# A change to a kernel

A Trainium2 kernel in raw Bass. Each change is traced through the code before it is run; then its result is given, and at the end why.

## The inputs

From the reference program:

~~~python
D_MODEL = 1024
BATCH = 1
SEQ = 256
DEPTH = 4
N_MIXERS = 3
HEAD_DIM = 64
RMS_EPS = 1e-6
SWA_Q_HEADS = D_MODEL // HEAD_DIM
SWA_KV_HEADS = SWA_Q_HEADS // 4
SWA_WINDOW = 128
ROPE_THETA = 150000.0
GLA_HEADS = 4
GLA_DK = D_MODEL // 2
GLA_DV = D_MODEL
GLA_RANK = 16
GLA_TAU = 16.0
GLA_CHUNK = 64
FOX_HEADS = D_MODEL // HEAD_DIM
FOX_BLOCK = 128
D_FF = -(-8 * D_MODEL // (3 * 256)) * 256
DEPTH_2 = 1
MIX_WIDTH = D_MODEL
WIDTH_A = MIX_WIDTH // 2
WIDTH_B = MIX_WIDTH - WIDTH_A
N_HEADS_A = WIDTH_A // HEAD_DIM
DIFF_V_DIM = 2 * HEAD_DIM
N_HEADS_B = WIDTH_B // DIFF_V_DIM
DILATED_PATTERNS = ((128, 1), (512, 4), (2048, 16))
D_FF_2 = 2816
CONV_WIDTH = 3
NUM_BUCKETS = 32
MAX_DISTANCE = 2048
N_BIAS_HEADS = N_HEADS_A + N_HEADS_B
Q_BLOCK = 128
EPS = 1e-6
NEG = -1e30
PROJ_WIDTH = 3 * WIDTH_A + 2 * N_HEADS_B * 2 * HEAD_DIM + WIDTH_B
_drawn_inputs = setup_inputs
def setup_inputs(seed=0):
    out = dict(first_inputs(seed))
    for name, value in second_inputs(seed + 1).items():
        if name != "x":
            out[name + "_2"] = value
    return out
def setup_inputs(seed=0):
    import zlib
    import numpy as np
    out = dict(_drawn_inputs(seed))
    spreads = {}
    factors = {'swa_sinks': 8.0,
     'gla_b_gate': 5.493,
     'gla_head_norm': 4.97,
     'q_norm_a_2': 8.0,
     'k_norm_a_2': 8.0,
     'q_norm_b_2': 6.807,
     'k_norm_b_2': 6.977,
     'lambda_q1_2': 3.159,
     'lambda_k1_2': 2.955,
     'lambda_q2_2': 16.102,
     'lambda_k2_2': 13.156,
     'conv_b_2': 5.098}
    for name, (base, spread) in spreads.items():
        noise = np.random.default_rng([zlib.crc32(name.encode()), seed]).standard_normal(out[name].shape)
        drawn = base * np.exp(spread * noise) if base else spread * noise
        out[name] = __import__('jax').numpy.asarray(drawn.astype(out[name].dtype))
    for name, factor in factors.items():
        out[name] = (out[name] * factor).astype(out[name].dtype)
    return out
~~~

## The kernel

This version passes the check below. Parts that the changes do not touch are left out, as marked.

~~~python
from contextlib import ExitStack
import itertools
import math
import numpy as np
import concourse.bass as bass
from concourse import mybir
F32 = mybir.dt.float32
F32R = mybir.dt.float32r
BF16 = mybir.dt.bfloat16
ACT = mybir.ActivationFunctionType
ALU = mybir.AluOpType
AXX = mybir.AxisListType.X
P = 128
D = 1024
S = 256
C = D // P
FF = 2816
STEPS = FF // 256
UC = 256
UNIT = 2048
RAW = 6
CV = 3
ADA_UNITS = 12
EPS = 1e-6
# ... lines 25 to 30 left out
LAMBDA_INIT = 0.8 - 0.6 * math.exp(0.0)
# ... lines 32 to 45 left out
CST_AT, CST_N = columns([("ones", P), ("ident", P), ("cos", S), ("sin", S), ("perm", P),
# ... lines 47 to 50 left out
CST_NOW = CST_AT["masks"] + 3 * P
# ... lines 52 to 68 left out
        self.final_norm = None
# ... lines 70 to 89 left out
def program(nc, weights, ada, c_in, x_in, cst_in, par_in, w16_in, onehot_in, rows, scratch, out, kinds=KINDS):
    plan = Plan(kinds)
# ... lines 92 to 94 left out
    with ctx:
        def sb(name, shape, dt=F32):
            return ctx.enter_context(nc.sbuf_tensor(name, shape, dt))
        def sem(name):
            return ctx.enter_context(nc.semaphore(name))
        raw = sb("raw", [P, RAW, UNIT])
        whi = sb("whi", [P, CV, UNIT], F32R)
        wlo = sb("wlo", [P, CV, UNIT], F32R)
        adar = sb("adar", [P, 2, UNIT])
        acc = sb("acc", [P, 2, 512])
        X = sb("X", [P, C, S])
        XN = sb("XN", [P, C, S])
        hhi = sb("hhi", [P, C, S], F32R)
        hlo = sb("hlo", [P, C, S], F32R)
        QT = sb("QT", [P, 8, S])
        KT = sb("KT", [P, 8, S])
        SCR = sb("SCR", [P, 6, 512])
        ahi = sb("ahi", [P, 2, 512], F32R)
        alo = sb("alo", [P, 2, 512], F32R)
        CST = sb("CST", [P, CST_N])
# ... lines 115 to 117 left out
        RB = sb("RB", [P, 2, S])
        MOD = sb("MOD", [P, 48 * len(kinds)])
        AFF = sb("AFF", [P, 2, C])
# ... lines 121 to 128 left out
        epsb, epsd, sublns, eps2 = (eps_both[:, i:i + 1] for i in range(4))
        FW = eps_both[:, 4:4 + C]
        nsink = sb("nsink", [P, 32])
        lam = sb("lam", [P, 8])
        EL = RB[:, 0, 0:16]
        zeros = sb("zeros", [16, P], BF16)
# ... lines 135 to 140 stand in the diff
        DIFF = acc[:, 0, :]
        XR, XR_LOG = acc[:, 1, 0:S], acc[:, 1, S:2 * S]
        IB = [0, 1, 4, 5]
        flat_scr = SCR[:].rearrange("p a b -> p (a b)")
        LC = flat_scr[0:16, 0:3 * S].rearrange("p (a b) -> p a b", a=3)
        LCK = alo[:, 1, S:2 * S]
        ALOW = adar[0:16, 1, 1024:1024 + S]
        def cst(name, n, a=0):
            return CST[:, CST_AT[name] + a:CST_AT[name] + a + n]
# ... lines 150 to 155 left out
        def bc(ap, n):
            return ap.unsqueeze(1).to_broadcast([P, n, ap.shape[1]])
        par_in_s, cst_in_s, x_in_s = sem("par_loaded"), sem("cst_loaded"), sem("x_loaded")
        w16_in_s, oh_in_s = sem("w16_loaded"), sem("onehot_loaded")
        cst2_in_s = sem("cst_first_layer_loaded")
# ... lines 161 to 163 left out
        ada_in = [sem(f"ada_loaded{i}") for i in range(2)]
        ada_early = [sem(f"ada_early_loaded{i}") for i in range(4)]
        ada_first = [sem(f"ada_first_layer_loaded{i}") for i in range(2)]
        hi_done, lo_done, pe_unit = sem("hi_split"), sem("lo_split"), sem("unit_multiplied")
        a_turned = sem("act_product_turned")
        y_part, y_copied, y_done = sem("down_rows_summed"), sem("down_rows_copied"), sem("down_bank_done")
        lo_first = sem("second_unit_low_half_first_chunks")
# ... lines 171 to 177 stand in the diff
        t_x, t_sq, t_sum, t_r = (sem("first_tokens_updated"), sem("first_tokens_squares"),
                                 sem("first_tokens_sums"), sem("first_tokens_roots"))
        t_h, t_hi, t_lo = sem("first_tokens_scaled"), sem("first_tokens_hi"), sem("first_tokens_lo")
        x_ready, aff_s = sem("x_updated"), sem("norm_affine")
        bank_read = sem("projection_read")
        aux_in, aux_pe, aux_roots, aux_done = sem("aux_squares"), sem("aux_product"), sem("aux_roots"), sem("aux_done")
# ... lines 184 to 195 left out
        vec_link, act_link = sem("vec_link"), sem("act_link")
        pro_act, pro_vec, pro_pe = sem("prologue_act"), sem("prologue_vec"), sem("prologue_pe")
        rel_ready = sem("bias_table_ready")
        rel_act, rel_vec, rel_pe = sem("bias_rows_copied"), sem("bias_table_low"), sem("bias_rows_ready")
        bias_out, bias_spread = sem("bias_stored"), sem("bias_repeated")
        bias_in = [sem(f"bias_loaded{i}") for i in range(2)]
        bias_add = sem("bias_counted")
# ... lines 203 to 208 stand in the diff
        def adds_to(n):
            return sum({"ffn": 3, "out": 5, "scaled": 3}.get(plan.place[m], 0) for m in range(n))
        def row_banks(s_):
            return PS[:, 2 * (s_ % 2):2 * (s_ % 2) + 2, :]
        def turned_bank(s_):
            return bank[2 * (s_ % 2)]
        def down_rows(t, h):
            return bank[4 + 2 * h + t]
        def down_copy(t, h):
            return SCR[:, (0, 1, 4, 5)[2 * h + t], :]
# ... lines 219 to 291 left out
        GV = (["z", "ls"] + [f"scan{h}" for h in range(4)] + ["dq", "dqc", "qe", "dk", "kd", "qf"]
# ... lines 293 to 295 left out
        GA = (["alow", "abs", "eneg", "ln1p", "el", "eb", "eq", "ek", "ef1", "ef0", "ef3", "ef2", "sq0", "sq1", "ln0", "rt0", "ln1", "rt1"]
              + ["sq2", "sq3", "silu0", "ln2", "rt2", "ln3", "rt3", "silu1"])
        GP = (["alow", "gate", "kt0", "kt1", "at1", "at0", "at3"] + [f"up{c}{h}" for h in range(4) for c in (0, 1)] + ["at2"]
# ... lines 299 to 317 left out
        def step(engine, name, ins):
            names, done = {"act": (GA, g_act), "vec": (GV, g_vec), "pe": (GP, g_pe)}[engine]
            assert names[step_of[engine]] == name
            step_of[engine] += 1
            ins.then_inc(done, 1)
        def gla_act(act, hi, read, root_set):
# ... lines 324 to 326 left out
            def silu(b):
                act.preload_act_table(ACT.Silu)
                act.wait_ge(bank_read, reads[kinds.index("gla"), 9 + 2 * b])
# ... lines 330 to 343 left out
            def out_hi(h):
                for e in range(2):
                    act.wait_ge(g_vec, gv[f"og{h}{e}"])
                    act.activation(mixed("gla", 2 * h + e)[0], G_GATED[h % 2][:, S * e:S * e + S], ACT.Copy).then_inc(o_hi, 1)
# ... lines 348 to 351 left out
            act.wait_ge(ada_mod, LOOP_ADA[kinds.index("gla")])
# ... lines 353 to 356 left out
            act.activation(onehot, acc[0:32, 1, :], ACT.Copy).then_inc(rel_ready, 1)
            act.activation(relhi[:], par("rel", 12)[0:32], ACT.Copy).then_inc(rel_ready, 1)
# ... lines 359 to 361 left out
            act.activation(acc[0:12, 0, :], bank[4][0:12, :], ACT.Copy).then_inc(rel_act, 1)
# ... lines 363 to 515 left out
        def gla_pe(pe, narrow, unit, idle_products):
# ... lines 517 to 584 left out
            pe.wait_ge(bank_read, reads[kinds.index("gla"), 7])
# ... lines 586 to 600 left out
        def _(sp):
            def load_unit(u, add=0, more=0):
                s_ = u % RAW
                loop = not isinstance(add, int)
                src = weights[bass.ds(sp.snap(u + more) if loop else u, 1)].rearrange("a p n -> p (a n)")
                if u >= RAW:
                    v = u - RAW
                    if v in WHOLE:
                        need = v + 1 + 6 * add
                        sp.wait_ge(pe_unit, sp.snap(need) if loop else need)
                    else:
                        need = splits(v) + 6 * add
                        sp.wait_ge(lo_done, sp.snap(need) if loop else need)
                if loop:
                    sp.nop()
                sp.dma_start(raw[:, s_, :], src).then_inc(raw_in[s_], 16)
            def load_ada(a, chunks=(0, 1)):
                loop = not isinstance(a, int)
                for h in chunks:
                    src = ada[bass.ds(sp.snap(2 * a + h) if loop else 2 * a + h, 1)].rearrange("a p n -> p (a n)")
                    if loop or a:
                        need = 4 * (a - 1) + 2 * (h + 1)
                        sp.wait_ge(ada_dot, sp.snap(need) if loop else need)
                    if loop:
                        sp.nop()
# ... lines 626 to 650 stand in the diff
                    if l and i in (3, 8, 11) and (i == 3 or len(mixer_ada(l)) == 3):
                        load_ada(mixer_ada(l)[(3, 8, 11).index(i)])
                f = plan.uffn[l]
                for u in range(plan.uout[l], f):
                    load_unit(u)
                load_unit(f)
                if l == 0:
                    sp.dma_start(CST[:, CST_NOW:], cst_in[:, CST_NOW:]).then_inc(rest_in_s, 16)
                    sp.dma_start(PAR[:, PAR_NOW:], par_in[:, PAR_NOW:]).then_inc(rest_in_s, 16)
                load_unit(f + 1)
                if more_b2(l):
                    sp.wait_ge(ada_dot, 4 * ADA_UNITS * (l + 1))
                    sp.dma_start(CB[:], bass.AP(tensor=c_in.tensor, offset=D, ap=[[0, P], [1, D]])).then_inc(c_in_s, 16)
                more = l + 1 < L
                a0 = LOOP_ADA[l]
                if kind == "gla":
                    sp.wait_ge(g_vec, len(GV))
                with sp.Fori(0, 5) as i:
                    for st in range(2):
                        for j in range(3):
                            load_unit(f + 2 + 3 * st + j, add=i, more=6 * i)
                        if more:
                            load_ada(a0 + 2 * i + st)
                load_unit(f + FFN_UNITS - 1)
                if more:
                    load_unit(plan.uin[l + 1])
                    load_unit(plan.uin[l + 1] + 1)
                    load_ada(a0 + 10, (0,))
                    load_unit(plan.uin[l + 1] + 2)
                    load_ada(a0 + 10, (1,))
            load_unit(U - 1)
            blocks = ((0, 2), (2, 4), (4, 6), (6, 7), (7, 8))
            for a, b in blocks:
                sp.wait_ge(x_ready, 8 * (plan.norms - 1) + b)
                sp.dma_start(out[:, a:b, :], X[:, a:b, :]).then_inc(out_s, 16)
            sp.wait_ge(out_s, 16 * len(blocks))
        @block.gpsimd
        def _(pool):
            for l, kind in enumerate(kinds):
# ... lines 690 to 699 left out
                if kind == "b2":
                    def bias_load(p):
                        if p == 0:
                            pool.wait_ge(bias_spread, 16)
                            pool.wait_ge(ada_dot, 4 * ADA_UNITS * L)
# ... lines 705 to 709 left out
                        for qt in range(2):
                            src = bass.AP(tensor=scratch.tensor, offset=h0 * P * 512 + P - 1 + P * (1 - qt),
                                          ap=[[511, P], [P * 512, nh], [1, S]])
                            dst = adar[:, p % 2, :].rearrange("p (h t s) -> p h t s", h=4, t=2)[:, 0:nh, qt, :]
                            pool.dma_start(dst, src).then_inc(bias_in[p % 2], 16)
# ... lines 715 to 719 left out
                def normalise(p):
# ... lines 721 to 723 left out
                    if kind == "b2":
                        t = t.rearrange("p h (q s) -> p (h q) s", q=2)
                        pool.tensor_tensor(t, t, rd.unsqueeze(2).to_broadcast([P, 4, S]), ALU.mult).then_inc(p_norm, 1)
                    else:
                        (a, b), (c, d) = segments(kind)
                        pool.tensor_tensor(t[:, :, a:b], t[:, :, a:b], rd[:, 0:2].unsqueeze(2).to_broadcast([P, 2, b - a]), ALU.mult)
                        pool.tensor_tensor(t[:, :, c:d], t[:, :, c:d], rd[:, 2:4].unsqueeze(2).to_broadcast([P, 2, d - c]), ALU.mult).then_inc(p_norm, 1)
                def first_ada(a, h):
                    pool.wait_ge(ada_dot, 4 * (a - 1) + 2 * (h + 1))
                    pool.dma_start(adar[:, h, :], ada[bass.ds(2 * a + h, 1)].rearrange("a p n -> p (a n)")).then_inc(ada_first[h], 16)
# ... lines 734 to 744 left out
                if kind == "b2":
# ... lines 746 to 748 left out
                    for k in range(C):
                        pool.tensor_tensor(X[:, k, :], X[:, k, :], XR, ALU.mult).then_inc(x_rooted, 1)
                    for k in range(C):
                        pool.wait_ge(x_rooted, k + 1)
                        pool.tensor_scalar(X[:, k, :], X[:, k, :], par("gain", 1, 8 * plan.final_norm + k), None, ALU.mult).then_inc(x_ready, 1)
# ... lines 754 to 762 left out
        def _(act):
            n_link = [0]
            def link(ins):
                n_link[0] += 1
                ins.then_inc(act_link, 1)
                act.wait_ge(act_link, n_link[0])
            def hi(u, add=0):
                act.wait_ge(raw_in[u % RAW], 16 * (u // RAW + 1) + 16 * add)
                if u >= CV:
                    if isinstance(add, int):
                        if slot_user(u) >= 0:
                            act.wait_ge(pe_unit, slot_user(u) + 1)
                    else:
                        act.wait_ge(pe_unit, u - CV + 1 + 6 * add)
                act.activation(whi[:, u % CV, :], raw[:, u % RAW, :], ACT.Copy).then_inc(hi_done, 1)
# ... lines 778 to 782 left out
            def squares(n, group):
                k, w = SQUARES[group]
                if n == 0:
                    act.wait_ge(x_in_s, 16)
# ... lines 787 to 793 left out
                act.activation(XN[:, k:k + w, :], X[:, k:k + w, :], ACT.Square).then_inc(norm_sq, 1)
            def norm_roots(n):
# ... lines 796 to 798 left out
                root(RB[:, 0, :], RB[:, 1, :], bank[3][:, 0:S], D, eps2 if n == plan.final_norm else epsb).then_inc(norm_r, 1)
            def final_squares(n):
                act.wait_ge(norm_lo, C * (plan.split_norm(n) + 1))
                for k in range(0, C, 2):
                    act.activation(XN[:, k:k + 2, :], X[:, k:k + 2, :], ACT.Square).then_inc(norm_sq, 1 if k < C - 2 else 2)
# ... lines 804 to 806 left out
            def norm_by_tokens(n, l):
                def high(k, h):
                    act.wait_ge(norm_h if h else t_h, C * plan.split_norm(n) + k + 1 if h else C * l + k + 1)
                    act.activation(hhi[:, k, tokens(h)], XN[:, k, tokens(h)], ACT.Identity, bias=MOD[:, 48 * l + 24 + k:48 * l + 25 + k]).then_inc(norm_hi if h else t_hi, 1)
                def roots(h):
                    act.wait_ge(norm_sum if h else t_sum, n + 1 if h else l + 1)
                    root(RB[:, 0, tokens(h)], RB[:, 1, tokens(h)], sum_bank(h), D).then_inc(norm_r if h else t_r, 1)
                squares(n, 3)
                act.wait_ge(t_x, l + 1)
                act.activation(XN[:, C - 1, tokens(0)], X[:, C - 1, tokens(0)], ACT.Square).then_inc(t_sq, 1)
                act.wait_ge(x_ready, 8 * n)
                act.activation(XN[:, C - 1, tokens(1)], X[:, C - 1, tokens(1)], ACT.Square).then_inc(norm_sq, 1)
# ... lines 819 to 824 left out
                    high(k, 1)
            def norm(n, l=None, which=0):
                if which and by_tokens(l):
                    norm_by_tokens(n, l)
                    return
# ... lines 830 to 842 stand in the diff
            for h in range(2):
                act.wait_ge(c_wide, h + 1)
                e = act.activation(CB[:, 512 * h:512 * h + 512], bank[h], ACT.Silu)
            e.then_inc(c_act, 1)
            softmax_set()
            if has_b2:
                act.wait_ge(final_w, 1)
                link(act.activation(FW, FW, ACT.Ln, bias=epsb[:]))
                act.activation(FW, FW, ACT.Exp, scale=0.5)
                act.wait_ge(pro_pe, 1)
                act.activation(lam[:, 2:4], bank[7][:, 0:2], ACT.Exp).then_inc(pro_act, 1)
            act.wait_ge(pro_vec, 2)
            norm_roots(0)
            for l, kind in enumerate(kinds):
# ... lines 857 to 860 left out
                if kind == "b2":
                    norm_roots(plan.final_norm)
                norm(plan.norm[l], l, 0)
                u0 = plan.uin[l]
                f0 = plan.uffn[l]
# ... lines 866 to 871 stand in the diff
                    unit_read(i, (QT[:, 2 * t:2 * t + 2, :], KT[:, 2 * t:2 * t + 2, :], V[:, :, UC * t:UC * t + UC])[i % 3])
                def rope_read(i):
                    a = aux0[l] + aux.index(i)
                    if a >= 2:
                        act.wait_ge(aux_done, a - 1)
                    unit_read(i, two(SCR[:, aux.index(i) % 2, :]))
                def square_read(i):
# ... lines 879 to 881 left out
                    act.wait_ge(pe_unit, u0 + i + 1)
                    act.activation(SCR[:, k % 2, :], bank[unit_bank(kind, i)][:], ACT.Square).then_inc(aux_in, 1)
                def head_root(i):
# ... lines 885 to 888 left out
                    t = SCR[:, 2 + k % 2, :]
# ... lines 890 to 907 left out
                def probs_copy(p):
# ... lines 909 to 913 left out
                    act.activation(probs_t(kind)[:, 0:h, 0:n], PS[:, 2:2 + h, 0:n], ACT.Copy).then_inc(pt_read, 1)
                def mixed_ready(p):
                    if mixed(kind, p)[0].tensor is hhi[:].tensor:
                        act.wait_ge(pe_unit, u0 + IN_UNITS[kind])
                def mixed_hi(p):
                    act.wait_ge(pv_done, pos0[l] + p + 1)
                    if whole_out(l):
                        act.activation(QT[:, p, :], value_bank(p), ACT.Copy).then_inc(o_whole, 1)
                        return
                    mixed_ready(p)
                    act.activation(mixed(kind, p)[0], value_bank(p), ACT.Copy).then_inc(o_hi, 1)
# ... lines 925 to 927 left out
                def diff_root(p):
                    act.wait_ge(d_sum, p + 1)
                    root(RB[:, 0, :], RB[:, 1, :], diff_bank(p), P, epsd).then_inc(d_root, 1)
                def diff_hi(p):
                    act.wait_ge(d_o, p + 1)
                    act.activation(mixed(kind, p)[0], DIFF[:, S:2 * S], ACT.Copy).then_inc(o_hi, 1)
# ... lines 934 to 942 left out
                if kind == "swa":
                    hi(u0 + 2)
                    if l == 0:
                        act.wait_ge(w16_in_s, 16)
                        act.wait_ge(cst2_in_s, 16)
                        act.activation(w16hi[:].rearrange("p a b -> p (a b)"), SCR[:, 4, 0:2 * P], ACT.Copy).then_inc(pro_act, 1)
# ... lines 949 to 991 left out
                if kind == "fox":
                    hi(u0 + 2)
                    act.activation(LCK, LCK.bitcast(F32), ACT.Copy, scale=0.0).then_inc(lc_hi, 1)
                    act.activation(SEL[:], cst("heads", 16), ACT.Copy).then_inc(lc_hi, 1)
# ... lines 996 to 1001 left out
                    act.activation(LC[:, 1, :], LC[:, 1, :], ACT.Ln, bias=1.0).then_inc(lc_act, 1)
# ... lines 1003 to 1005 left out
                    act.activation(LCK[0:16, :], LC[:, 2, :], ACT.Copy).then_inc(lc_hi, 1)
# ... lines 1007 to 1135 left out
                def ffn_gate(s_, add=0):
                    first = isinstance(add, int)
                    if kind == "b2":
                        for h in range(2):
                            act.wait_ge(pe_unit, (f if s_ == 0 else f + 2 + 3 * (s_ - 1)) + h + 1 + 6 * add)
                            if not (first and s_ == 0):
                                act.wait_ge(a32_done, STEPS * l + s_ + 2 * add)
                            for t in range(2):
                                w = PAR_AT["conv"] + 16 * s_ + 8 * h + 4 * t
                                dst = SCR[:, h, 256 * t:256 * t + 256]
# ... lines 1146 to 1150 left out
                        act.activation(SCR[:, 2, :], src, ACT.Silu).then_inc(sg_done, 1)
                    else:
                        act.wait_ge(pe_unit, (f if s_ == 0 else f + 2 + 3 * (s_ - 1)) + 2 + 6 * add)
                        if not (first and s_ == 0):
                            act.wait_ge(a32_done, STEPS * l + s_ + 2 * add)
                        act.activation(two(SCR[:, 2, :]), row_banks(s_)[:, :, 0:S], ACT.Silu).then_inc(sg_done, 1)
                def ffn_hi(s_, add=0):
# ... lines 1158 to 1163 left out
                    act.activation(ahi[:, s_ % 2, :], src, ACT.Copy).then_inc(ahi_done, 1)
                def down_copies(h):
                    for t in range(2):
                        if (h, t) == (1, 1):
                            act.wait_ge(pe_unit, f + FFN_UNITS - 1)
                        else:
                            act.wait_ge(y_part, 3 * l + 2 * h + t + 1)
                        act.activation(down_copy(t, h), down_rows(t, h)[:], ACT.Copy).then_inc(y_copied, 1)
# ... lines 1172 to 1200 left out
        def _(v):
            n_link = [0]
            def link(ins):
                n_link[0] += 1
                ins.then_inc(vec_link, 1)
                v.wait_ge(vec_link, n_link[0])
            def lo(u, add=0):
                v.wait_ge(hi_done, splits(u) + 6 * add)
                v.tensor_tensor(wlo[:, u % CV, :], raw[:, u % RAW, :], whi[:, u % CV, :].bitcast(F32), ALU.subtract).then_inc(lo_done, 1)
            def lo_part(u, part):
                v.wait_ge(hi_done, splits(u))
                half = slice(UNIT // 2 * part, UNIT // 2 * part + UNIT // 2)
                e = v.tensor_tensor(wlo[:, u % CV, half], raw[:, u % RAW, half], whi[:, u % CV, half].bitcast(F32), ALU.subtract)
                e.then_inc(lo_done if part else lo_first, 1)
            def ada_sum(a, h, par_):
                if isinstance(a, int) and 4 <= a < LOOP_ADA[0]:
                    v.wait_ge(ada_first[h], 16 * (a - 4) + 16)
                elif isinstance(a, int) and a in (1, 2):
                    v.wait_ge(ada_early[2 * (a - 1) + h], 16)
                elif isinstance(a, int) and a < 4:
                    v.wait_ge(ada_in[h], 16 + 16 * (a == 3))
                else:
                    v.wait_ge(ada_in[h], 16 * (a - 7))
                if h == 0 and not (isinstance(a, int) and a < 2):
                    v.wait_ge(ada_mod, a - 1)
                for j in range(2):
                    w = adar[:, h, D * j:D * j + D]
                    if isinstance(a, int) and a in (1, 2):
                        w = raw[:, 2 * a + h, D * j:D * j + D]
                    v.tensor_tensor_reduce(out=w, in0=w, in1=CB[:], scale=1.0, scalar=0.0, op0=ALU.mult, op1=ALU.add,
                                           accum_out=AS[:, par_, 2 * h + j:2 * h + j + 1]).then_inc(ada_dot, 1)
            def ada_add(a, par_, col):
                v.wait_ge(ada_dot, 4 * a + 4)
                v.tensor_tensor(MOD[:, bass.ds(col, 4)], AS[:, par_, :], PAR[:, bass.ds(PAR_AT["ada_b"] + col, 4)], ALU.add).then_inc(ada_mod, 1)
            def ada_all(a):
# ... lines 1236 to 1244 stand in the diff
                v.wait_ge(aff_s, 2 * l + which + 1)
                if kinds[l] == "b2" and which == 0:
                    link(v.tensor_tensor(AFF[:, 0, :], AFF[:, 0, :], par("gain", 8, 8 * plan.final_norm), ALU.mult))
            def final_adds(n):
                for k, after in ((4, 5 * n + 5), (2, None), (1, None)):
                    if after:
# ... lines 1251 to 1254 left out
                    v.tensor_tensor(XN[:, 0:k, :], XN[:, 0:k, :], XN[:, k:2 * k, :], ALU.add).then_inc(norm_add, 1)
            added = [0]
            def add_squares(n, a, b, group=None):
                if group:
                    v.wait_ge(norm_sq, 5 * n + group)
                else:
# ... lines 1261 to 1276 stand in the diff
                                           in1=hhi[:, k, :].bitcast(F32), op0=ALU.add, op1=ALU.subtract).then_inc(norm_lo, 1)
# ... lines 1278 to 1285 stand in the diff
                def scaled(k, h):
                    v.scalar_tensor_tensor(out=XN[:, k, tokens(h)], in0=X[:, k, tokens(h)], scalar=AFF[:, 1, k:k + 1], in1=RB[:, 1, tokens(h)],
                                           op0=ALU.mult, op1=ALU.mult).then_inc(norm_h if h else t_h, 1)
                def low(k, h):
                    v.wait_ge(norm_hi if h else t_hi, C * plan.split_norm(n) + k + 1 if h else C * l + k + 1)
                    v.scalar_tensor_tensor(out=hlo[:, k, tokens(h)], in0=XN[:, k, tokens(h)], scalar=MOD[:, 48 * l + 24 + k:48 * l + 25 + k],
                                           in1=hhi[:, k, tokens(h)].bitcast(F32), op0=ALU.add, op1=ALU.subtract).then_inc(norm_lo if h else t_lo, 1)
                for h in range(2):
                    if h:
                        v.wait_ge(norm_r, n + (plan.final_norm is None or n < plan.final_norm))
                    else:
                        v.wait_ge(t_r, l + 1)
                    for k in range(C):
                        scaled(k, h)
                        if k >= 2:
                            low(k - 2, h)
                    low(C - 2, h)
                    low(C - 1, h)
            v.memset(one_row, 1.0).then_inc(pro_vec, 1)
            link(v.memset(zeros[:], 0.0))
            v.memset(eps2[:], EPS * EPS)
            v.memset(epsb[:], EPS).then_inc(pro_vec, 1)
            v.wait_ge(par_in_s, 16)
            if has_b2:
                v.tensor_tensor(FW, par("gain", C, 8 * plan.final_norm), par("gain", C, 8 * plan.final_norm), ALU.mult).then_inc(final_w, 1)
            link(v.tensor_scalar(nsink[:], par("sinks", 32), -1.0, None, ALU.mult))
            link(v.tensor_scalar(sublns[:], par("subln", 1), 1.0 - LAMBDA_INIT, None, ALU.mult))
# ... lines 1313 to 1323 stand in the diff
                affine(l, 0)
# ... lines 1325 to 1340 stand in the diff
                    k = aux.index(i)
                    a = aux0[l] + k
                    rt = two(SCR[:, k % 2, :])
                    turned = two(SCR[:, 2, :])
                    v.wait_ge(aux_pe, a + 1)
                    v.tensor_tensor(rt, rt, bc(cst("cos", S), 2), ALU.mult)
                    link(v.tensor_tensor(turned, two(aux_bank(kind, k)[:]), bc(cst("sin", S), 2), ALU.mult))
                    dst = QT[:, 2 * k - 2:2 * k, :] if k else KT[:, 0:2, :]
                    v.tensor_tensor(dst, rt, turned, ALU.add).then_inc(aux_done, 1)
                    v.wait_ge(aux_done, a + 1)
                def head_norm(i):
                    k, t = aux.index(i), i // 3
                    v.wait_ge(aux_roots, k + 1)
                    v.wait_ge(bank_read, reads[l, i])
                    x = (QT, KT)[i % 3][:, 2 * t:2 * t + 2, :].rearrange("p a b -> p (a b)")
                    v.scalar_tensor_tensor(out=x, in0=x, scalar=par("qkn", 1, i % 3 + 2 * (t < 2)), in1=SCR[:, 2 + k % 2, :],
                                           op0=ALU.mult, op1=ALU.mult).then_inc(aux_done, 1)
                def mask_max(p):
# ... lines 1359 to 1363 left out
                    elif p >= 2:
# ... lines 1365 to 1395 left out
                def recips(p):
# ... lines 1397 to 1400 left out
                    if not is_diff(kind, p):
                        v.reciprocal(rd, den).then_inc(att_den, 1)
# ... lines 1403 to 1414 left out
                def mixed_lo(p):
                    v.wait_ge(o_hi, halves0(l) + p + 1)
                    h, w = mixed(kind, p)
                    v.tensor_tensor(w, value_bank(p), h.bitcast(F32), ALU.subtract).then_inc(o_lo, 1)
# ... lines 1419 to 1424 left out
                def diff_lo(p):
# ... lines 1426 to 1428 left out
                    v.tensor_tensor(w, DIFF[:, S:2 * S], h.bitcast(F32), ALU.subtract).then_inc(o_lo, 1)
                if l == 0:
                    v.wait_ge(cst2_in_s, 16)
                    v.wait_ge(pro_act, 1 + has_b2)
                    v.tensor_tensor(w16lo[:].rearrange("p a b -> p (a b)"), SCR[:, 4, 0:2 * P], w16hi[:].rearrange("p a b -> p (a b)").bitcast(F32), ALU.subtract).then_inc(pro_vec, 1)
# ... lines 1434 to 1649 left out
                v.wait_ge(pe_unit, plan.uout[l] + OUT_UNITS)
                if by_tokens(l):
                    for h in range(2):
                        k = C - 1
                        v.scalar_tensor_tensor(out=X[:, k, tokens(h)], in0=out_bank(OUT_UNITS - 1, 1)[:, tokens(h)], scalar=MOD[:, 48 * l + 16 + k:48 * l + 17 + k],
                                               in1=X[:, k, tokens(h)], op0=ALU.mult, op1=ALU.add).then_inc(x_ready if h else t_x, 1)
# ... lines 1656 to 1669 left out
                def ffn_act(s_, add=0):
                    if kind == "b2":
                        for h in range(2):
# ... lines 1673 to 1676 left out
                            for tap in range(2):
                                for t in range(2):
                                    w = PAR_AT["conv"] + 16 * s_ + 8 * h + 4 * t + (0 if tap == 0 else 2) + 32 * add
                                    src = b[:, t, 0:S - 1] if tap == 0 else b[:, t, 1:S]
                                    dst = d[:, t, 1:S] if tap == 0 else d[:, t, 0:S - 1]
                                    if tap:
                                        v.wait_ge(cv_vec, base + 1 + t)
                                    v.scalar_tensor_tensor(out=dst, in0=src, scalar=PAR[:, bass.ds(w, 1)], in1=dst, op0=ALU.mult, op1=ALU.add).then_inc(cv_vec, 1)
# ... lines 1685 to 1691 left out
                    if kind == "b2":
                        v.tensor_tensor(SCR[:, 3, :], val, SCR[:, 2, :], ALU.mult).then_inc(a32_done, 1)
                    else:
                        v.tensor_tensor(two(SCR[:, 3, :]), val, two(SCR[:, 2, :]), ALU.mult).then_inc(a32_done, 1)
                def act_lo(s_, add=0):
                    v.wait_ge(ahi_done, STEPS * l + s_ + 1 + 2 * add)
                    src = SCR[:, 3, :] if kind == "b2" else turned_bank(s_)[:]
                    v.tensor_tensor(alo[:, s_ % 2, :], src, ahi[:, s_ % 2, :].bitcast(F32), ALU.subtract).then_inc(alo_done, 1)
# ... lines 1700 to 1732 left out
                for k in range(8):
# ... lines 1734 to 1737 left out
                    else:
                        v.wait_ge(pe_unit, f + FFN_UNITS)
                    v.scalar_tensor_tensor(out=X[:, k, :], in0=down_bank(k), scalar=MOD[:, 48 * l + 40 + k:48 * l + 41 + k],
                                           in1=X[:, k, :], op0=ALU.mult, op1=ALU.add).then_inc(x_ready, 1)
# ... lines 1742 to 1749 left out
        def _(pe):
# ... lines 1751 to 1759 left out
            def project(u, b, token_major=False, middle=None):
# ... lines 1761 to 1772 left out
                m.then_inc(pe_unit, 1)
            def idle_products(n, b):
                full = CST[:].bitcast(BF16)
                for _ in range(n):
                    pe.matmul(bank[b][:], full[:, 0:P], full[:, 0:512], start=True, stop=True)
            def warm(idle, cleared=()):
                full = CST[:].bitcast(BF16)
                none = full[:, 2 * (CST_AT["masks"] + 3 * P):2 * (CST_AT["masks"] + 3 * P) + P]
                for b in cleared:
                    pe.matmul(bank[b][:], none, none[:, 0:1].to_broadcast([P, 512]), start=True, stop=True)
                idle_products(idle, 0)
            def project_pair(u, before, idle=0, source=lambda c: (hhi[:, c, :], hlo[:, c, :]), high=None, cleared=(), first_low=None):
                warm(idle, cleared)
                for b in range(2):
                    pe.matmul(bank[b][:], zeros[:], zeros[:, 0:1].to_broadcast([16, 512]), start=True, stop=True)
# ... lines 1788 to 1792 left out
                if high:
                    high()
                    for b in range(2):
                        for t in range(2):
                            for a in range(2):
                                pe.matmul(bank[b][:, S * t:S * t + S], ws[a][:, (u + b) % CV, P * t:P * t + P], source(0)[0], start=False, stop=False, skip_group_check=True)
                    before(0)
                    for b in range(2):
                        for t in range(2):
                            pe.matmul(bank[b][:, S * t:S * t + S], whi[:, (u + b) % CV, P * t:P * t + P], source(0)[1], start=False, stop=False, skip_group_check=True)
                for c in range(1 if high else 0, C):
                    before(c)
                    if first_low and c == C // 2:
                        unit_ready(u + 1)
                    for b in range(2):
                        for t in range(2):
                            m = split_product(bank[b][:, S * t:S * t + S], lambda a: ws[a][:, (u + b) % CV, UC * c + P * t:UC * c + P * t + P],
                                              lambda x: source(c)[x], False, c == C - 1)
# ... lines 1811 to 1830 stand in the diff
                    if c in (6, 7):
                        pe.wait_ge(norm_sq, 5 * n + c - 2)
                    elif plan.place[n] == "ffn":
                        pe.wait_ge(norm_add, adds_to(n) + c // 2 + 1)
                    elif plan.place[n] == "out":
                        pe.wait_ge(norm_add, adds_to(n) + 5)
                    elif c % 2 == 0:
                        pe.wait_ge(norm_sq, 5 * n + c // 2 + 1)
                    m = pe.matmul(bank[3][:, 0:S], ones, XN[:, c, :], start=(c == 0), stop=(c == C - 1))
                m.then_inc(norm_sum, 1)
            def first_high(m):
                def high():
                    pe.wait_ge(norm_hi, C * m + 1)
                return high
            def norm_parts(m):
                def before(c):
                    pe.wait_ge(norm_lo, C * m + c + 1)
# ... lines 1848 to 1852 left out
            pe.wait_ge(cst_in_s, 16)
            if has_b2:
                pe.wait_ge(pro_vec, 3)
                pe.matmul(bank[7][:, 0:2], ones, lam[:, 0:2], start=True, stop=True).then_inc(pro_pe, 1)
            for l, kind in enumerate(kinds):
                sum_squares(plan.final_norm if kind == "b2" else plan.norm[l])
# ... lines 1859 to 1864 left out
                def unit(i, middle=None):
                    if kind == "gla":
                        pe.wait_ge(bank_read, reads[l, i - 2])
                    elif i >= 3:
                        pe.wait_ge(bank_read, reads[l, {3: 0, 4: 1}.get(i, i - 2)])
                    project(u0 + i, unit_bank(kind, i), i in VALUE_UNITS[kind], middle)
                def aux_product(i):
                    k = aux.index(i)
                    a = aux0[l] + k
                    if kind == "swa":
                        pe.wait_ge(bank_read, reads[l, i])
# ... lines 1876 to 1885 left out
                    pe.matmul(aux_bank(kind, k)[:], w, SCR[:, k % 2, :], start=True, stop=True).then_inc(aux_pe, 1)
                def scores(p):
                    t = p // 2
                    if kind == "fox":
                        pe.wait_ge(bank_read, reads[l, 3 * t + 1])
# ... lines 1891 to 1928 left out
                def values(p):
                    pe.wait_ge(pt_read, pos0[l] + p + 1)
                    if kind == "swa":
                        pe.wait_ge(bank_read, reads[l, 2])
                        if p < 3:
                            pe.wait_ge(aux_done, aux0[l] + 3 + p)
                    else:
                        pe.wait_ge(bank_read, reads[l, 3 * (p // 2) + 2])
# ... lines 1937 to 1968 left out
                def out_part(p):
                    u = plan.uout[l]
                    if p == 0:
                        pe.wait_ge(bank_read, reads[l, IN_UNITS[kind] - 1])
# ... lines 1973 to 1975 left out
                    for b in range(2):
                        for t in range(2):
                            m = mixed_part(u + b, p, out_bank(b, t), t, p == 0 and t == 0, p == PAIRS - 1)
                        if p == PAIRS - 1:
                            m.then_inc(pe_unit, 1)
# ... lines 1981 to 1987 left out
                if l == 0:
                    pe.wait_ge(cst2_in_s, 16)
# ... lines 1990 to 2169 left out
                def first_rows(u, m):
                    unit_ready(u)
                    for t in range(2):
                        done, low, n = (norm_hi, norm_lo, C * m) if t else (t_hi, t_lo, C * l)
# ... lines 2174 to 2290 left out
def pack(i, kinds, source):
# ... lines 2292 to 2295 left out
    units, ada, ada_b, gains = [], [], [], []
# ... lines 2297 to 2365 left out
~~~

## The check

Each version is built for the chip and then run in the instruction-level simulator with its race detector on. The run must end, and the outputs must be finite and agree with the reference within bounds. A version can fail by a data race, a semaphore race, a deadlock, NaN or inf, wrong values, a read of memory that it has not written, or a refusal by the build. The simulator fills memory that was never written with NaN and refuses most reads of bytes that still belong to an earlier tile. The race detector takes semaphore waits and drains, with what follows from them, as order. Queue order serves between TensorE's matmuls and transposes, except in the row-tile case below; on another engine it does not order a compute instruction's write after an earlier compute instruction's read, whatever the distance. It also counts as data races, when nothing orders them, two engines on one PSUM bank and 32-partition quadrant, reads included; two matmuls from different row tiles of one tiling mode into one bank and quadrant; and two Pool instructions in which different Q7 cores both read or both write the same 16 partitions, the cores being counted from each operand's start partition. A wait on an engine's compute instruction covers its earlier compute instructions. Most reads of SBUF or PSUM bytes last written under another tensor's name are refused, padding included.

## Change 1, to the kernel above

~~~diff
--- before.py
+++ after.py
@@ -135,6 +135,7 @@
         rel_both = sb("rel_both", [32, 24], F32R)
         relhi, rello = rel_both[:, 0:12], rel_both[:, 12:24]
         onehot = alo[0:32, 0, :]
+        shift_cols = RB[:, 0, S - 4:S]
         V = XN[:].rearrange("p c s -> p (c s)").rearrange("p (t n) -> p t n", t=2)
         PS = ctx.enter_context(nc.psum_tensor("PS", [P, 8, 512], F32))
         bank = [PS[:, i, :] for i in range(8)]
@@ -171,7 +172,6 @@
         c_in_s, c_act = sem("c_loaded"), sem("c_silu")
         ada_dot, ada_mod = sem("ada_rows_dotted"), sem("ada_ready")
         norm_sq, norm_sum, norm_r = sem("norm_squares"), sem("norm_sums"), sem("norm_roots")
-        norm_whole = sem("first_norm_whole")
         norm_h, norm_hi, norm_lo = sem("norm_scaled"), sem("norm_hi"), sem("norm_lo")
         final_w, x_root, x_rooted = sem("final_weights"), sem("final_root"), sem("x_times_root")
         norm_add, out_half = sem("squares_added"), sem("last_out_block_half")
@@ -203,6 +203,8 @@
         out_s = sem("stored")
         has_b2 = "b2" in kinds
         LOOP_ADA = [ADA_UNITS * (l + 1) - (2 if l < 2 else 0) for l in range(L)]
+        def first_of(a):
+            return (2, 3, 0, 1)[a]
         def mixer_ada(l):
             return range(LOOP_ADA[l - 1] + STEPS, LOOP_ADA[l]) if l else range(4, LOOP_ADA[0])
         SQUARES = ((0, 2), (2, 2), (4, 2), (6, 1), (7, 1))
@@ -626,25 +628,28 @@
                     sp.dma_start(adar[:, h, :], src).then_inc(ada_in[h], 16)
             sp.dma_start(c_row, c_in[0:1, :]).then_inc(c_in_s, 16)
             sp.dma_start(PAR[:, 0:PAR_NOW], par_in[:, 0:PAR_NOW]).then_inc(par_in_s, 16)
+            sp.dma_start(CST[:, 0:2 * P], cst_in[:, 0:2 * P]).then_inc(cst_in_s, 16)
+            sp.dma_start(X[:], x_in).then_inc(x_in_s, 16)
+            def first_half(dst, k, done):
+                k = 2 * first_of(k // 2) + k % 2
+                sp.dma_start(dst, ada[k:k + 1].rearrange("a p n -> p (a n)")).then_inc(done, 16)
             for h in range(2):
-                sp.dma_start(adar[:, h, :], ada[h:h + 1].rearrange("a p n -> p (a n)")).then_inc(ada_in[h], 16)
-            for k in range(4):
-                sp.dma_start(raw[:, 2 + k, :], ada[2 + k:3 + k].rearrange("a p n -> p (a n)")).then_inc(ada_early[k], 16)
-                if k == 1:
-                    sp.dma_start(CST[:, 0:2 * P], cst_in[:, 0:2 * P]).then_inc(cst_in_s, 16)
-            sp.dma_start(X[:], x_in).then_inc(x_in_s, 16)
+                first_half(adar[:, h, :], h, ada_in[h])
+            for k in range(2):
+                first_half(raw[:, 2 + k, :], 2 + k, ada_early[k])
+            load_unit(0)
+            load_unit(1)
+            for k in range(2, 4):
+                first_half(raw[:, 2 + k, :], 2 + k, ada_early[k])
             for h in range(2):
                 sp.wait_ge(ada_dot, 2 * (h + 1))
-                sp.dma_start(adar[:, h, :], ada[6 + h:7 + h].rearrange("a p n -> p (a n)")).then_inc(ada_in[h], 16)
-            load_unit(0)
-            load_unit(1)
-            sp.wait_ge(ada_dot, 6)
-            load_unit(2)
-            sp.dma_start(CST[:, 2 * P:CST_NOW], cst_in[:, 2 * P:CST_NOW]).then_inc(cst2_in_s, 16)
-            sp.dma_start(SCR[:, 4, 0:2 * P], w16_in).then_inc(w16_in_s, 16)
-            for k in range(3, 6):
+                first_half(adar[:, h, :], 6 + h, ada_in[h])
+            for k in range(2, 6):
                 sp.wait_ge(ada_dot, 2 * (k + 1))
                 load_unit(k)
+                if k == 3:
+                    sp.dma_start(SCR[:, 4, 0:2 * P], w16_in).then_inc(w16_in_s, 16)
+                    sp.dma_start(CST[:, 2 * P:CST_NOW], cst_in[:, 2 * P:CST_NOW]).then_inc(cst2_in_s, 16)
             for l, kind in enumerate(kinds):
                 for i in range(3 if l else 6, IN_UNITS[kind]):
                     load_unit(plan.uin[l] + i)
@@ -830,13 +835,8 @@
                 if n and plan.place[n] != "scaled":
                     norm_roots(n)
                 if n == 0:
-                    for k in range(C):
-                        act.wait_ge(norm_h, k + 1)
-                        act.activation(XN[:, k, :], XN[:, k, :], ACT.Identity, bias=MOD[:, k:k + 1]).then_inc(norm_whole, 1)
-                    for k in range(C):
-                        act.wait_ge(norm_whole, k + 1)
-                        act.activation(hhi[:, k, :], XN[:, k, :], ACT.Copy).then_inc(norm_hi, 1)
-                elif n != plan.final_norm:
+                    act.wait_ge(ada_mod, 4)
+                if n != plan.final_norm:
                     for k in range(C):
                         act.wait_ge(norm_h, C * plan.split_norm(n) + k + 1)
                         act.activation(hhi[:, k, :], XN[:, k, :], ACT.Identity, bias=MOD[:, 48 * l + 24 * which + k:48 * l + 24 * which + k + 1]).then_inc(norm_hi, 1)
@@ -866,6 +866,12 @@
                 aux = aux_units.get(kind, [])
                 def unit_read(i, dst, scale=1.0):
                     act.wait_ge(pe_unit, u0 + i + 1)
+                    if l == 0 and i < 2:
+                        link(act.activation(shift_cols[:, 2 * i:2 * i + 2], bank[(3, 7)[i]][:, 0:2], ACT.Copy))
+                        for t in range(2):
+                            e = act.activation(dst[:, t, :], bank[i][:, S * t:S * t + S], ACT.Identity, bias=shift_cols[:, 2 * i + t:2 * i + t + 1])
+                        e.then_inc(bank_read, 1)
+                        return
                     act.activation(dst, two(bank[unit_bank(kind, i)][:]), ACT.Copy, scale=scale).then_inc(bank_read, 1)
                 def triple_read(i):
                     t = i // 3
@@ -1236,9 +1242,9 @@
                 for h in range(2):
                     ada_sum(a, h, a % 2)
             def ada_read(a):
-                ada_add(a, a % 2, 4 * a)
+                ada_add(a, a % 2, 4 * (first_of(a) if a < 4 else a))
             def affine(l, which):
-                v.wait_ge(ada_mod, ADA_UNITS * l + (3 if which == 0 else 9) + 1)
+                v.wait_ge(ada_mod, ADA_UNITS * l + (3 if which == 0 else 9) + 1 if l or which else 2)
                 sc = MOD[:, 48 * l + 8 + 24 * which:48 * l + 16 + 24 * which]
                 v.scalar_tensor_tensor(out=AFF[:, which, :], in0=sc, scalar=1.0, in1=par("gain", 8, 8 * plan.norm[l] + 8 * which),
                                        op0=ALU.add, op1=ALU.mult).then_inc(aff_s, 1)
@@ -1261,16 +1267,19 @@
                     v.wait_ge(norm_add, added[0])
                 added[0] += 1
                 v.tensor_tensor(XN[:, a, :], XN[:, a, :], XN[:, b, :], ALU.add).then_inc(norm_add, 1)
+            def lambdas():
+                if has_b2:
+                    v.wait_ge(pro_act, 1)
+                    link(v.tensor_tensor(lam[:, 4:5], lam[:, 3:4], lam[:, 2:3], ALU.subtract))
+                    link(v.tensor_scalar(lam[:, 5:6], lam[:, 4:5], -LAMBDA_INIT, None, ALU.add))
+                    link(v.tensor_scalar(lam[:, 4:5], lam[:, 5:6], -1.0, 1.0, ALU.mult, ALU.max))
+                    link(v.tensor_tensor(lam[:, 4:5], lam[:, 4:5], lam[:, 5:6], ALU.max))
+                    link(v.reciprocal(lam[:, 6:7], lam[:, 4:5]))
+                    link(v.tensor_tensor(lam[:, 7:8], lam[:, 6:7], lam[:, 5:6], ALU.mult))
+                    link(v.tensor_scalar(epsd[:], lam[:, 6:7], lam[:, 6:7], EPS, ALU.mult, ALU.mult))
+                    link(v.tensor_scalar(epsd[:], epsd[:], 1e-36, None, ALU.max))
             def norm(n, l=None, which=0):
                 v.wait_ge(norm_r, n + (plan.final_norm is None or n < plan.final_norm))
-                if n == 0:
-                    for k in range(C):
-                        v.scalar_tensor_tensor(out=XN[:, k, :], in0=X[:, k, :], scalar=AFF[:, 0, k:k + 1], in1=RB[:, 1, :],
-                                               op0=ALU.mult, op1=ALU.mult).then_inc(norm_h, 1)
-                    for k in range(C):
-                        v.wait_ge(norm_hi, k + 1)
-                        v.tensor_tensor(hlo[:, k, :], XN[:, k, :], hhi[:, k, :].bitcast(F32), ALU.subtract).then_inc(norm_lo, 1)
-                    return
                 def low(k):
                     v.wait_ge(norm_hi, C * plan.split_norm(n) + k + 1)
                     v.scalar_tensor_tensor(out=hlo[:, k, :], in0=XN[:, k, :], scalar=MOD[:, 48 * l + 24 * which + k:48 * l + 24 * which + k + 1],
@@ -1278,8 +1287,17 @@
                 for k in range(C):
                     v.scalar_tensor_tensor(out=XN[:, k, :], in0=X[:, k, :], scalar=AFF[:, which, k:k + 1], in1=RB[:, 1, :],
                                            op0=ALU.mult, op1=ALU.mult).then_inc(norm_h, 1)
-                    if k >= 2:
+                    if k >= 2 and n:
                         low(k - 2)
+                if n == 0:
+                    lambdas()
+                    ada_all(2)
+                    ada_read(2)
+                    ada_all(3)
+                    ada_read(3)
+                    v.wait_ge(ada_mod, 4)
+                    for k in range(C - 2):
+                        low(k)
                 low(C - 2)
                 low(C - 1)
             def norm_by_tokens(n, l):
@@ -1313,11 +1331,10 @@
             lq = par("lam", 4).rearrange("p (a b) -> p a b", b=2)
             v.tensor_tensor(lam[:, 0:2], lq[:, :, 0], lq[:, :, 1], ALU.mult).then_inc(pro_vec, 1)
             v.wait_ge(c_act, 1)
-            for a in range(4):
-                ada_all(a)
-                if a >= 1:
-                    ada_read(a - 1)
-            ada_read(3)
+            ada_all(0)
+            ada_all(1)
+            ada_read(0)
+            ada_read(1)
             for l, kind in enumerate(kinds):
                 if l == 0:
                     v.wait_ge(x_in_s, 16)
@@ -1325,16 +1342,6 @@
                 norm(plan.norm[l], l, 0)
                 if l:
                     ada_read(LOOP_ADA[l - 1] + 10)
-                elif has_b2:
-                    v.wait_ge(pro_act, 1)
-                    link(v.tensor_tensor(lam[:, 4:5], lam[:, 3:4], lam[:, 2:3], ALU.subtract))
-                    link(v.tensor_scalar(lam[:, 5:6], lam[:, 4:5], -LAMBDA_INIT, None, ALU.add))
-                    link(v.tensor_scalar(lam[:, 4:5], lam[:, 5:6], -1.0, 1.0, ALU.mult, ALU.max))
-                    link(v.tensor_tensor(lam[:, 4:5], lam[:, 4:5], lam[:, 5:6], ALU.max))
-                    link(v.reciprocal(lam[:, 6:7], lam[:, 4:5]))
-                    link(v.tensor_tensor(lam[:, 7:8], lam[:, 6:7], lam[:, 5:6], ALU.mult))
-                    link(v.tensor_scalar(epsd[:], lam[:, 6:7], lam[:, 6:7], EPS, ALU.mult, ALU.mult))
-                    link(v.tensor_scalar(epsd[:], epsd[:], 1e-36, None, ALU.max))
                 u0 = plan.uin[l]
                 aux = aux_units.get(kind, [])
                 def rope(i):
@@ -1811,20 +1818,28 @@
                         if c == C - 1:
                             m.then_inc(pe_unit, 1)
             def whole_pair():
-                idle_products(8, 0)
-                pe.wait_ge(ada_dot, 16)
+                for n in (4, 6, 8):
+                    idle_products(7, 0)
+                    pe.wait_ge(ada_dot, n)
                 idle_products(3, 0)
+                for b in (0, 1, 3, 7):
+                    if b == 3:
+                        pe.wait_ge(norm_r, 1)
+                    pe.matmul(bank[b][:], zeros[:], zeros[:, 0:1].to_broadcast([16, 512]), start=True, stop=True)
                 for b in range(2):
-                    pe.matmul(bank[b][:], zeros[:], zeros[:, 0:1].to_broadcast([16, 512]), start=True, stop=True)
                     pe.wait_ge(raw_in[b], 16)
-                for c in range(C):
-                    pe.wait_ge(norm_whole, c + 1)
-                    for b in range(2):
+                    for c in range(C):
+                        pe.wait_ge(norm_h, c + 1)
                         for t in range(2):
-                            m = pe.matmul(bank[b][:, S * t:S * t + S], raw[:, b, UC * c + P * t:UC * c + P * t + P], XN[:, c, :],
+                            pe.matmul(bank[b][:, S * t:S * t + S], raw[:, b, UC * c + P * t:UC * c + P * t + P], XN[:, c, :],
+                                      start=False, stop=c == C - 1, skip_group_check=True)
+                pe.wait_ge(ada_mod, 4)
+                for b in range(2):
+                    for t in range(2):
+                        for c in range(C):
+                            m = pe.matmul(bank[(3, 7)[b]][:, t:t + 1], raw[:, b, UC * c + P * t:UC * c + P * t + P], MOD[:, c:c + 1],
                                           start=False, stop=c == C - 1, skip_group_check=True)
-                        if c == C - 1:
-                            m.then_inc(pe_unit, 1)
+                    m.then_inc(pe_unit, 1)
             def sum_squares(n):
                 parts = {"ffn": (0, 2, 6, 4, 7), "out": (0, 6, 7)}.get(plan.place[n], range(C))
                 for c in parts:
~~~

### Trace

1. The hunks in order.
- `shift_cols` is a view of `RB[:, 0, 252:256]`.
- `norm_whole` is removed.
- `first_of` = (2,3,0,1).
- SP prologue: `CST[:, 0:2P]` and `X` load early. Ada halves are permuted into `adar` and `raw` slots 2 to 5. Units 0 and 1 load earlier, and w16 and cst2 move to k == 3.
- ACT `norm(0)`: waits `ada_mod` 4, then takes the common path to `hhi`.
- ACT `unit_read`: for layer 0, i < 2, adds a bias copied from bank 3 or 7.
- DVE: `ada_read` column, `affine` wait of 2, `lambdas()`, and ada blocks 2 and 3 moved inside `norm(0)`.
- PE `whole_pair`: new idle waits, zeroing of banks 0, 1, 3, 7, main products on the scaled `XN`, then shift products into banks 3 and 7.

2. Ada permutation. `k = 2 * first_of(k // 2) + k % 2` gives:
- k=0,1 → halves 4,5
- k=2,3 → 6,7
- k=4,5 → 0,1
- k=6,7 → 2,3

Destinations are `adar` 0,1, `raw` 2,3, `raw` 4,5, then `adar` again. `ada_sum` reads `adar` for a=0, `raw[:, 2 * a + h]` = 2,3 for a=1 and 4,5 for a=2, and `adar` at `ada_in` 32 for a=3. `ada_add` writes column `4 * first_of(a)`: 8, 12, 0, 4, and takes `ada_b` at the same column. Each half meets its own column.

3. Is any slot overwritten while it is being dotted? `ada_dot` rises by 2 per half. `adar[:, h]` is refilled at 2 and 4, after a=0's halves. Units 2..5 wait `2 * (k + 1)` = 6, 8, 10, 12: a=1 h=0 ends at 6, a=1 h=1 at 8, a=2 at 10 and 12. Each matches the slot's last in-place product. Pool's `first_ada(4, h)` waits 14 and 16, which are a=3's halves. Closed.

4. Does moving a=2,3 behind `norm_r` make a cycle? DVE runs a=0 (4) and a=1 (8), then `ada_read` 0 and 1, so `ada_mod` is 2. `affine(0,0)` parses as `(... ) if l or which else 2`, so it waits 2 and reads `MOD[:, 8:16]`, exactly the columns written. `norm_r` 1 needs the squares of `X` and bank 3's sum; their loads are issued with no wait. PE runs `sum_squares` before `whole_pair`, so its 4, 6, 8 waits do not hold that back. ada 2's data sits in `raw` 4,5 with no wait, and ada 3's load needs only 2 and 4. `ada_sum(2)` waits `ada_mod` 1 and `ada_sum(3)` waits 2, both reached, so `AS` parity reuse is ordered. SP's waits 10 and 12 come from DVE work that does not need units 4 or 5. No cycle.

5. `lambdas()` waits `pro_act` 1. ACT issues that before `norm_roots(0)`, and PE's lam product precedes `sum_squares`. It is met. The links are the same dependent chain.

6. `norm(0)` on DVE. Eight `scaled` writes of `XN` raise `norm_h` to 8; `low(k)` runs only after `ada_mod` 4. ACT waits `ada_mod` 4, then `norm_h` k+1, and writes `hhi[k] = XN + MOD[k]`, raising `norm_hi`. DVE's `low(0..5)`, `low(6)`, `low(7)` compute `XN + shift - hhi`. All totals stay C, so later targets do not move. `XN` is now not rewritten by ACT, so PE, ACT and DVE all only read it. `XN` is aliased by `V`: V's first write after the norm, the unit 2 read, waits `pe_unit` 3, behind both whole units and behind a product that needs `hlo`.

7. PSUM banks in `whole_pair`. Idle products hit bank 0, which ACT's Silu reads. ACT's printed order puts Silu before `norm_roots(0)`, and the squares have no printed issue before Silu. PE has waited on `norm_sq` in `sum_squares`, which covers the Silu reads. Bank 3 was read by `root`, and bank 7's two columns by the lam Exp; the zeroing loop waits `norm_r` 1 at b == 3, before both 3 and 7. That wait covers ACT's earlier instructions. Closed.

8. Accumulation. The Trainium skill's PSUM page says a `first_mm` matmul clears the bank's bits and sets those of its columns. The zero product spans 512 columns of each bank with `start=True`, so every later `start=False` adds onto zero. No further start occurs in that bank. Bank 0 holds two 256-column groups, and bank 3 columns 0 and 1. The shift product is `raw` [128,128] fp32 against `MOD[:, c:c+1]`, giving [128,1] fp32, legal on each operand. Values: W^T(x·scale) plus W^T·shift, per output feature. The feature is the partition within block t, so a per-partition bias of column t is right.

9. `pe_unit`. `m.then_inc` follows the t and c loops for each b. `pe_unit` 1 means bank 0 and bank 3 are complete; 2 means banks 1 and 7. While ACT reads 0 and 3, PE may still write 7, a different bank. `raw[0]` is refilled at `pe_unit` 1 for a WHOLE unit, after the last shift product of b=0; `raw[1]` likewise at 2.

10. `unit_read`. `link` orders the copy of `shift_cols` before its use as a bias operand. Slices `2i..2i+1` are disjoint for i = 0 and 1. `dst[:, t, :]` is valid on `two(SCR[...])`. The second activation raises `bank_read` once, as before.

11. Is `RB[:, 0, 252:256]` in use? `root(0)` wrote row 0 and read it for the Exp behind `norm_r`. ACT then waited `norm_h`, which DVE raises after `norm_r`, so that read is ordered before the new write. DVE reads only `RB[:, 1]`. Layer 0's attention uses of `RB` are not printed, so they are left open.

12. Can a later product hit bank 3 or 7 before ACT reads them? `unit(2)` waits for no `bank_read`, and aux 0 waits only unit 0's read. `unit_bank` and `aux_bank` are in left-out lines. A choice of 3 for unit 2, or 7 for aux 0, would race; nothing printed shows it. Unit 2 needs its own bank beside 0 and 1, since unit 3 waits read 0 and unit 4 waits read 1.

13. w16 and cst2 load after `ada_dot` 8 instead of 6. PE, ACT and DVE wait `cst2_in_s`, and ACT waits `w16_in_s`. Idle products read 256 fp32 columns of `CST`, all covered by `cst_in_s`.

14. Weighing. Every printed count, slot and bank agrees. The riskiest new access is ACT's read of banks 3 and 7. Its writes close by `pe_unit`, and its earlier readers by `norm_r` 1. The remaining exposure is the unseen bank map. The forecast is a pass, with a PSUM data race as the likeliest alternative.

Verdict before the run: it passes the check (chance of passing: 80 in 100).

### Result

The version passed the check. It also gave the right result on a Trainium2 chip.

## Why change 1 passed

A near version failed with a data race:

~~~text
PsumBankConflict: PSUM bank conflict (core 0): Activation READ(PS) and the earlier PE WRITE(PS) both use PSUM bank 3, partitions 0-31, and nothing orders them: the earlier instruction is PE instruction #97 and engine Activation is only synchronized with PE instructions through #86.
Prior Instruction I-5355 :  PE Matmult out=[dt.float32@PS_set+1539:[[4096, 128], [1, 1]]] in=[dt.float32@MOD_set+2:[[240, 128], [1, 1]], dt.float32@raw_set+2688:[[12288, 128], [1, 128]]] start_tensor_calc=False stop_tensor_calc=False tile_size=(128, 128) tile_position=(0, 0) 
[cut]
~~~

From that version to this one:

~~~diff
--- before.py
+++ after.py
@@ -868,5 +868,5 @@
                     act.wait_ge(pe_unit, u0 + i + 1)
                     if l == 0 and i < 2:
-                        link(act.activation(shift_cols[:, 2 * i:2 * i + 2], bank[3][:, 2 * i:2 * i + 2], ACT.Copy))
+                        link(act.activation(shift_cols[:, 2 * i:2 * i + 2], bank[(3, 7)[i]][:, 0:2], ACT.Copy))
                         for t in range(2):
                             e = act.activation(dst[:, t, :], bank[i][:, S * t:S * t + S], ACT.Identity, bias=shift_cols[:, 2 * i + t:2 * i + t + 1])
@@ -1823,5 +1823,5 @@
                     pe.wait_ge(ada_dot, n)
                 idle_products(3, 0)
-                for b in (0, 1, 3):
+                for b in (0, 1, 3, 7):
                     if b == 3:
                         pe.wait_ge(norm_r, 1)
@@ -1838,5 +1838,5 @@
                     for t in range(2):
                         for c in range(C):
-                            m = pe.matmul(bank[3][:, 2 * b + t:2 * b + t + 1], raw[:, b, UC * c + P * t:UC * c + P * t + P], MOD[:, c:c + 1],
+                            m = pe.matmul(bank[(3, 7)[b]][:, t:t + 1], raw[:, b, UC * c + P * t:UC * c + P * t + P], MOD[:, c:c + 1],
                                           start=False, stop=c == C - 1, skip_group_check=True)
                     m.then_inc(pe_unit, 1)
~~~

The easiest place to break is ACT's early read of the shift products. `whole_pair` raises `pe_unit` once per `b`, and ACT's `act.wait_ge(pe_unit, u0 + i + 1)` lets it read unit 0's products while PE is still multiplying for `b = 1`. The line that keeps this safe is `bank[(3, 7)[b]][:, t:t + 1]`, matched in `unit_read` by `bank[(3, 7)[i]][:, 0:2]`: ACT reads bank 3 while PE writes bank 7.

The near version put all four columns into bank 3. Its message fits exactly. `PS_set+1539` is bank 3, column 3 (1536 + 3), so `b = 1`, `t = 1`. `MOD_set+2` is `c = 2`, and 2688 = 2048 + 2·256 + 128 agrees. That product is the eleventh after the first `pe_unit` increment, and 86 + 11 = 97. ACT was ordered only through #86. Its columns 0 and 1 were finished, but the bank was still being written.

The deciding rule is in the message and in the Trainium skill's PSUM page: two engines may not touch one bank and 32-partition quadrant unordered, even in disjoint columns. The page measures this as a real collision on trn2.

Bank 7 needs its own zeroing, which `for b in (0, 1, 3, 7)` gives, after `norm_r` 1, which ACT raises after its lam Exp has read bank 7.

The trace in hindsight. The forecast was right. Step 9 decided it: after `pe_unit` 1, ACT reads banks 0 and 3 while PE may write 7, "a different bank". Step 7 added the wait that protects bank 7's earlier reader. The `ada_dot` waits 6, 8, 10, 12, the columns 8, 12, 0, 4 and the halves in step 2 all recount.

Steps 7, 9, 11 and 12 leaned on left-out lines: where the first squares are issued, `WHOLE`, the body of `root`, and `unit_bank` with `aux_bank`. The pass settles the open doubts of steps 11 and 12 for the checker: no unordered use of `RB[:, 0, 252:256]`, bank 3 or bank 7 was found. The chip run gave the right result.

To carry over. When a producer signals in the middle of a series of matmuls so that another engine can read early, check that every later matmul of the series lands in another PSUM bank (or quadrant) than the one being read, or is ordered after that read, since disjoint columns do not separate them.
